# A change to a kernel

A Trainium2 kernel in Tile. Each change is traced through the code before it is run; then its result is given, and at the end why.

## The inputs

From the reference program:

~~~python
D_MODEL = 1024
BATCH = 1
SEQ = 1024
DEPTH = 1
MEM_LEN = 256
DIFF_HEADS = 8
DIFF_HEAD_DIM = 64
DIFF_V_DIM = 2 * DIFF_HEAD_DIM
DIFF_QK_WIDTH = DIFF_HEADS * 2 * DIFF_HEAD_DIM
DIFF_WIDTH = DIFF_HEADS * DIFF_V_DIM
CONV_WIDTH = D_MODEL
CONV_K = 3
MEM_HEADS = 4
MEM_HEAD_DIM = 256
MEM_WIDTH = MEM_HEADS * MEM_HEAD_DIM
N_BRANCH = 3
D_FF = 4 * D_MODEL
Q_BLOCK = 128
NORM_EPS = 1e-6
MASK_VALUE = -1e30
SPLIT_SIZES = (DIFF_QK_WIDTH, DIFF_QK_WIDTH, DIFF_WIDTH, 3 * CONV_WIDTH, MEM_WIDTH, N_BRANCH * D_MODEL)
SPLIT_POINTS = tuple(int(v) for v in np.cumsum(SPLIT_SIZES)[:-1])
PROJ_WIDTH = int(sum(SPLIT_SIZES))
kernel_name = "hybrid_diffattn_shortconv_memxattn_block"
_drawn_inputs = setup_inputs
def setup_inputs(seed: int = 0) -> dict:
    key = jax.random.key(seed)
    ks = jax.random.split(key, 26)
    f32 = jnp.float32
    L = DEPTH
    def nrm(k, shape, scale):
        return jax.random.normal(k, shape, f32) * scale
    def gain(k, shape):
        return 1.0 + 0.05 * jax.random.normal(k, shape, f32)
    return {
        'x': nrm(ks[0], (BATCH, SEQ, D_MODEL), 1.0),
        'mem': nrm(ks[1], (BATCH, MEM_LEN, D_MODEL), 1.0),
        'norm_mix_g': gain(ks[2], (L, D_MODEL)),
        'norm_mem_g': gain(ks[3], (L, D_MODEL)),
        'w_in': nrm(ks[4], (L, D_MODEL, PROJ_WIDTH), D_MODEL ** -0.5),
        'b_gate': nrm(ks[5], (L, N_BRANCH * D_MODEL), 0.1),
        'q_norm_g': gain(ks[6], (L, DIFF_HEAD_DIM)),
        'k_norm_g': gain(ks[7], (L, DIFF_HEAD_DIM)),
        'lam_q1': nrm(ks[8], (L, DIFF_HEAD_DIM), 0.1),
        'lam_k1': nrm(ks[9], (L, DIFF_HEAD_DIM), 0.1),
        'lam_q2': nrm(ks[10], (L, DIFF_HEAD_DIM), 0.1),
        'lam_k2': nrm(ks[11], (L, DIFF_HEAD_DIM), 0.1),
        'subln_g': gain(ks[12], (L, DIFF_V_DIM)),
        'w_attn_o': nrm(ks[13], (L, DIFF_WIDTH, D_MODEL), DIFF_WIDTH ** -0.5),
        'conv_w': nrm(ks[14], (L, CONV_K, CONV_WIDTH), CONV_K ** -0.5),
        'w_conv_o': nrm(ks[15], (L, CONV_WIDTH, D_MODEL), CONV_WIDTH ** -0.5),
        'w_mem_kv': nrm(ks[16], (L, D_MODEL, 2 * MEM_WIDTH), D_MODEL ** -0.5),
        'mq_norm_g': gain(ks[17], (L, MEM_HEAD_DIM)),
        'mk_norm_g': gain(ks[18], (L, MEM_HEAD_DIM)),
        'w_mem_o': nrm(ks[19], (L, MEM_WIDTH, D_MODEL), MEM_WIDTH ** -0.5),
        'w_o': nrm(ks[20], (L, D_MODEL, D_MODEL), D_MODEL ** -0.5),
        'norm_mlp_g': gain(ks[21], (L, D_MODEL)),
        'w_mlp_in': nrm(ks[22], (L, D_MODEL, D_FF), D_MODEL ** -0.5),
        'w_mlp_out': nrm(ks[23], (L, D_FF, D_MODEL), D_FF ** -0.5),
    }
def setup_inputs(seed=0):
    import zlib
    import numpy as np
    out = dict(_drawn_inputs(seed))
    spreads = {}
    factors = {'norm_mem_g': 8.0,
     'k_norm_g': 2.818,
     'lam_k1': 24.24,
     'lam_q2': 8.0,
     'subln_g': 12.867,
     'mq_norm_g': 8.0,
     'mk_norm_g': 8.0,
     'norm_mlp_g': 3.69}
    for name, (base, spread) in spreads.items():
        noise = np.random.default_rng([zlib.crc32(name.encode()), seed]).standard_normal(out[name].shape)
        drawn = base * np.exp(spread * noise) if base else spread * noise
        out[name] = __import__('jax').numpy.asarray(drawn.astype(out[name].dtype))
    for name, factor in factors.items():
        out[name] = (out[name] * factor).astype(out[name].dtype)
    return out
~~~

## The kernel

This version passes the check below. Parts that the changes do not touch are left out, as marked.

~~~python
import math
from contextlib import ExitStack
import concourse.bass as bass
import concourse.tile as tile
from concourse import mybir
from concourse.masks import make_identity
from concourse._compat import with_exitstack
F32 = mybir.dt.float32
F32R = mybir.dt.float32r
BF16 = mybir.dt.bfloat16
AF = mybir.ActivationFunctionType
ALU = mybir.AluOpType
AX = mybir.AxisListType
PSUM = bass.MemoryType.PSUM
DRAM = bass.MemoryType.DRAM
P = 128
D = 1024
S = 1024
NT = S // P
KT = D // P
HEADS = 8
HD = 64
MEM = 256
MH = 4
MHD = 256
DFF = 4096
EPS = 1e-6
MASK = -1e30
BIG = 3.0e38
LAM_INIT = 0.8 - 0.6 * math.exp(-0.3 * 0)
# ... lines 31 to 34 left out
SLOTS = {"s": 22, "m": 8, "fw": 4}
def f(ap):
    return ap.bitcast(F32)
@with_exitstack
def tile_hybrid_block(ctx: ExitStack, tc: tile.TileContext, x, mem, norm_mix_g, norm_mem_g, w_in, b_gate,
# ... lines 40 to 42 left out
    V, A, G = nc.vector, nc.scalar, nc.gpsimd
    def after(ins, prev):
        kind = mybir.DependencyInfo(mybir.DependencyClass.NoSync, mybir.DependencyReason.DATA)
        tc.add_manual_dep(ins.ins, prev.ins.name, kind, reason="order")
    class InOrder:
        def __init__(self):
            self.prev = None
        def __call__(self, ins):
            if self.prev is not None:
                after(ins, self.prev)
            self.prev = ins
            return ins
# ... lines 55 to 57 left out
        def matmul(cls, *a, **kw):
            return cls.pin(nc.tensor.matmul(*a, **kw))
        @classmethod
        def transpose(cls, *a, **kw):
            return cls.pin(nc.tensor.transpose(*a, **kw))
    pin_load = InOrder()
    def load(dst, src):
        return pin_load(nc.sync.dma_start(dst, src))
    def store(dst, src):
        return nc.scalar.dma_start(dst, src)
    x, mem, out = x[0], mem[0], out[0]
    w_in, b_gate, conv_w = w_in[0], b_gate[0], conv_w[0]
    w_attn_o, w_conv_o, w_mem_o, w_o = w_attn_o[0], w_conv_o[0], w_mem_o[0], w_o[0]
    w_mem_kv, w_mlp_in, w_mlp_out = w_mem_kv[0], w_mlp_in[0], w_mlp_out[0]
    const = ctx.enter_context(tc.tile_pool(name="const", bufs=1))
    dram = ctx.enter_context(tc.tile_pool(name="dram", bufs=1, space=DRAM))
    sm = ctx.enter_context(tc.tile_pool(name="sm", bufs=1))
    old = ctx.enter_context(ExitStack())
    pool = old.enter_context(tc.tile_pool(name="pool", bufs=1))
    psum = old.enter_context(tc.tile_pool(name="psum", bufs=2, space=PSUM))
    def slot(name, dtype=F32R, shape=(P, S), tag="s"):
        return pool.tile(list(shape), dtype, tag=tag, bufs=SLOTS[tag], name=name)
    def rowt(name, dtype=F32):
        return pool.tile([P, S], dtype, tag="e", bufs=3, name=name)
    def rawt(name, shape=(P, S)):
        return pool.tile(list(shape), F32, tag="raw", bufs=3, name=name)
    def whs(name):
        return pool.tile([P, 384], F32R, tag="wh", bufs=18, name=name)
    def small(tag, shape, dtype=F32, bufs=2):
        return pool.tile(list(shape), dtype, tag=tag, bufs=bufs, name=tag)
    def ps_mm(n=512):
        return psum.tile([P, n], F32, tag="mm", name="ps_mm")
    def ps_sc(n=S):
        return psum.tile([P, n], F32, tag="sc", name="ps_sc")
    def ps_tr():
        return psum.tile([P, 4, P], F32, tag="tr", name="ps_tr")
    ident = const.tile([P, P], F32, name="ident")
    make_identity(nc, ident)
    mask = const.tile([P, S], BF16, name="mask")
    maskf = small("sq", (P, P))
    G.memset(maskf, 0.0)
    G.affine_select(out=maskf, in_=maskf, compare_op=ALU.is_ge, fill=MASK, base=0, pattern=[[-1, P]],
                    channel_multiplier=1)
    V.memset(mask[:, 0:S - P], 0.0)
    V.tensor_copy(mask[:, S - P:S], maskf)
    mhalf = const.tile([P, 4], F32, name="mhalf")
    G.memset(mhalf, -0.5)
    warm = const.tile([P, 1], F32, name="warm")
    A.activation(warm, mhalf[:, 0:1], AF.Exp)
    def col(name, src, n):
        t = const.tile([P, n], F32, name=name)
        with nc.allow_non_contiguous_dma(reason="small gains"):
            nc.scalar.dma_start(t, src.rearrange("(k p) -> p k", p=P))
        return t
    def row(name, src, n):
        t = const.tile([P, n], F32, name=name)
        nc.scalar.dma_start(t, src.unsqueeze(0).broadcast_to([P, n]))
        return t
    last_norm = [None]
    def rstd_of(ss, n, width, tag):
        r = sm.tile([P, width], F32, tag=tag, bufs=3, name="r")
        G.tensor_scalar(r, ss, 1.0 / n, EPS, op0=ALU.mult, op1=ALU.add)
        last_norm[0] = G.tensor_tensor(out=r, in0=r, in1=mhalf[:, 0:width], op=ALU.pow)
        return r
    turn = [0]
    def split_lo(lo, raw, hi, eng=None):
        turn[0] += 1
        eng = eng or (V if turn[0] % 2 else G)
        eng.tensor_tensor(out=lo, in0=raw, in1=f(hi), op=ALU.subtract)
    def load_w(src, n, kind, eng=None):
        kt = src.shape[0] // P
        per = min((384 if kind == "wh" else S) // n, kt)
        nr = min(S // n, kt)
        sv = src.rearrange("(k p) n -> p k n", p=P)
        his, los = [], []
        for r0 in range(0, kt, nr):
            raw = rawt("raw", (P, nr, n))
            load(raw, sv[:, r0:r0 + nr, :])
            for k0 in range(0, nr, per):
                m = min(per, nr - k0)
                mk = whs if kind == "wh" else (lambda nm: slot(nm, tag=kind))
                hi, lo = (mk(nm)[:, 0:m * n].rearrange("p (k n) -> p k n", n=n) for nm in ("whi", "wlo"))
                for a in range(0, m, max(512 // n, 1)):
                    b = min(m, a + max(512 // n, 1))
                    A.copy(out=hi[:, a:b, :], in_=raw[:, k0 + a:k0 + b, :])
                    split_lo(lo[:, a:b, :], raw[:, k0 + a:k0 + b, :], hi[:, a:b, :], eng)
                for q in range(m):
                    his.append(hi[:, q, :])
                    los.append(lo[:, q, :])
        return his, los
    def mm3_steps(ps, lhs, rhs):
        n = len(lhs[0])
        for k in range(n):
            for i, (a, b) in enumerate(((0, 0), (0, 1), (1, 0))):
                T.matmul(ps, lhsT=lhs[a][k], rhs=rhs[b][k], start=k == 0 and i == 0, stop=k == n - 1 and i == 2)
                yield
    def mm3(ps, lhs, rhs):
        for _ in mm3_steps(ps, lhs, rhs):
            pass
    class ByTok:
        def __init__(self, name):
            self.name, self.z = name, {}
        def alloc(self, hf, tag="s"):
            for c in range(2):
                for kk in range(KT // 2):
                    self.z[c, hf, kk] = slot(f"{self.name}{c}{hf}{kk}", shape=(P, 2, 512), tag=tag)
        def tok(self, t):
            return [[self.z[c, t // 4, k // 2][:, k % 2, (t % 4) * P:(t % 4 + 1) * P] for k in range(KT)]
                    for c in range(2)]
        def half(self, hf):
            return [[self.z[c, hf, k // 2][:, k % 2, :] for k in range(KT)] for c in range(2)]
        def put(self, t, xn, parts=(0, 4)):
            sl = slice((t % 4) * P, (t % 4 + 1) * P)
            for k0 in parts:
                tp = ps_tr()
                for j in range(4):
                    T.transpose(tp[:, j, :], xn[:, (k0 + j) * P:(k0 + j + 1) * P], ident)
                dst = [[self.z[c, t // 4, (k0 + j) // 2][:, :, sl] for c in range(2)] for j in (0, 2)]
                for j in range(2):
                    A.copy(out=dst[j][0], in_=tp[:, 2 * j:2 * j + 2, :])
                for j in range(2):
                    V.tensor_tensor(out=dst[j][1], in0=tp[:, 2 * j:2 * j + 2, :], in1=f(dst[j][0]), op=ALU.subtract)
    class ByChan:
        def __init__(self):
            self.z = [[], []]
        def add(self, name, tags=("s", "s")):
            for c in range(2):
                self.z[c].append(slot(f"{name}{c}", tag=tags[c]))
            return self.z[0][-1], self.z[1][-1]
        def tok(self, t):
            return [[a[:, t * P:(t + 1) * P] for a in z] for z in self.z]
        def half(self, hf):
            return [[a[:, hf * 512:(hf + 1) * 512] for a in z] for z in self.z]
    def norm_rows(xt, g_row, step=D):
        ss = sm.tile([P, 1], F32, tag="ss1", bufs=3, name="ss")
        A.activation(small("osl", (P, S), BF16), xt, AF.Square, accum_out=ss)
        r = rstd_of(ss, D, 1, "r1")
        for n in range(0, D, step):
            a = xt[:, n:n + step]
            V.scalar_tensor_tensor(out=a, in0=a, scalar=r, in1=g_row[:, n:n + step], op0=ALU.mult, op1=ALU.mult)
        return xt
    def gain_row(g):
        t = slot("g_row", F32)
        load(t, g[0].unsqueeze(0).broadcast_to([P, D]))
        return t
    m_dram = dram.tile([KT, P, S], F32, name="m_dram")
    c_dram = dram.tile([KT, P, S], F32, name="c_dram")
    o_dram = dram.tile([KT, P, S], F32, name="o_dram")
    z_dram = dram.tile([3, KT, P, S], F32, name="z_dram")
    NG = DFF // 512
    sw1 = [dram.tile([D // 2, DFF // 2], F32, name=f"sw1{i}") for i in range(4)]
    sw2 = [dram.tile([DFF // 2, D // 2], F32, name=f"sw2{i}") for i in range(4)]
# ... lines 210 to 220 left out
    def load_unit(i):
        return load_w(units[i], MHD, "fw" if i % 2 else "wh")
# ... lines 223 to 233 left out
    def mem_tok(t):
        return [[memT[c][k // 4][:, k % 4, t * P:(t + 1) * P] for k in range(KT)] for c in range(2)]
    def normed(ps):
        ss = sm.tile([P, 1], F32, tag="ss1", bufs=3, name="ss")
        kn = small("qk", (P, MHD), bufs=3)
        A.activation(kn, ps, AF.Square, accum_out=ss)
        r = rstd_of(ss, MHD, 1, "r1")
        V.tensor_scalar(kn, ps, r, None, op0=ALU.mult)
        return kn
    mg = const.tile([P, 3, 2], F32, name="mg")
# ... lines 244 to 246 left out
    V.tensor_tensor(out=mg[:, 2, :], in0=mg[:, 0, :], in1=mg[:, 1, :], op=ALU.mult)
# ... lines 248 to 254 left out
    def norm_x(t):
        xt = rowt("xt")
        load(xt, x[t * P:(t + 1) * P, :])
        xns[t] = norm_rows(xt, gx_row)
    def put_x(t):
        k0 = put.get(t, 0)
        put[t] = k0 + 4
        hT.put(t, xns[t], (k0,))
# ... lines 263 to 266 left out
        wn = load_unit(2 * m + 1)
# ... lines 268 to 303 left out
    def q_proj(i):
        m, t = i // NT, i % NT
        if t == 2 and m + 1 < MH:
            wq[m + 1] = load_unit(2 * MH + m + 1)
        ps = ps_mm(MHD)
        yield from mm3_steps(ps, hT.tok(t), wq[m])
        qns[i] = normed(ps)
    def run(gen, n=None):
        while n is None or n > 0:
            try:
                next(gen)
            except StopIteration:
                return
            if n is not None:
                n -= 1
    qns = {}
    pts = {}
    def mem_av(j):
        m, hf = j // 2, j % 2
        pT = pts.pop(j)
        ps = ps_sc().rearrange("p (d n) -> p d n", d=2)
        for d in range(2):
            mm3(ps[:, d, :], [[vm[c][m][:, i, d * P:(d + 1) * P] for i in range(2)] for c in range(2)],
                [[pT[c][:, i, :] for i in range(2)] for c in range(2)])
        om = slot("om", F32, (P, 2, 512))
        A.copy(out=om, in_=ps)
        store(m_dram[2 * m:2 * m + 2, :, hf * 512:(hf + 1) * 512].rearrange("d p s -> p d s"), om)
    gqk = const.tile([P, 4], F32, name="gqk")
# ... lines 332 to 335 left out
    V.tensor_tensor(out=gqk[:, 2:3], in0=gqk[:, 0:1], in1=gqk[:, 1:2], op=ALU.mult)
# ... lines 337 to 342 left out
    ls = const.tile([P, 4], F32, name="ls")
    lv4 = lv.rearrange("p (a b) d -> p a b d", a=2)
    V.tensor_tensor(out=lw, in0=lv4[:, :, 0, :], in1=lv4[:, :, 1, :], op=ALU.mult)
    V.tensor_reduce(out=ls[:, 0:2], in_=lw, axis=AX.X, op=ALU.add)
    A.activation(ls[:, 2:4], ls[:, 0:2], AF.Exp)
    neglam = const.tile([P, 1], F32, name="neglam")
    V.tensor_tensor(out=neglam, in0=ls[:, 3:4], in1=ls[:, 2:3], op=ALU.subtract)
# ... lines 350 to 353 left out
    cw = const.tile([P, 3, KT], F32, name="cw")
    with nc.allow_non_contiguous_dma(reason="small gains"):
        for j in range(3):
            nc.scalar.dma_start(cw[:, j, :], conv_w[j].rearrange("(k p) -> p k", p=P))
    def conv_unit(c, u, c0, st):
        def post(hf, ps):
            sl = slice(hf * 512, (hf + 1) * 512)
            if u == 0:
                if hf == 0:
                    st["i"] = slot("inner", F32, tag="m")
                A.copy(out=st["i"][:, sl], in_=ps)
            elif u == 1:
                V.tensor_tensor(out=st["i"][:, sl], in0=ps, in1=st["i"][:, sl], op=ALU.mult)
                if hf == 1:
                    inner = st["i"]
                    y = st["y"] = slot("y", F32, tag="m")
                    for h0 in (0, 512):
                        A.activation(y[:, h0:h0 + 512], inner[:, h0:h0 + 512], AF.Copy, scale=cw[:, 2, c:c + 1])
                    for h0 in (0, 512):
                        for j in (1, 2):
                            z0 = max(h0, j)
                            V.scalar_tensor_tensor(out=y[:, z0:h0 + 512], in0=inner[:, z0 - j:h0 + 512 - j],
                                                   scalar=cw[:, 2 - j, c:c + 1], in1=y[:, z0:h0 + 512],
                                                   op0=ALU.mult, op1=ALU.add)
            else:
                y = st["y"]
                V.tensor_tensor(out=y[:, sl], in0=ps, in1=y[:, sl], op=ALU.mult)
                if hf == 1:
                    store(c_dram[c], y)
        return w_in[:, c0 + c * P:c0 + (c + 1) * P], post
    def gate_unit(c, b):
        z = [None]
        def post(hf, ps):
            if hf == 0:
                z[0] = slot("z", F32)
            A.copy(out=z[0][:, hf * 512:(hf + 1) * 512], in_=ps)
            if hf == 1:
                store(z_dram[b, c], z[0])
        c0 = GATE0 + b * D + c * P
        return w_in[:, c0:c0 + P], post
    def fill_steps():
        us = []
        for c in range(KT):
            st = {}
            us += [conv_unit(c, u, c0, st) for u, c0 in enumerate((XC0, GC0, GB0))]
            us += [gate_unit(c, b) for b in range(3)]
        n = len(us)
        order = [(i, hf) for i in range(n - 2) for hf in range(2)]
        order += [(i, hf) for hf in range(2) for i in (n - 2, n - 1)]
        w = {0: load_w(us[0][0], P, "fw")}
        for i, hf in order:
            if hf == 0 and i + 1 < n:
                w[i + 1] = load_w(us[i + 1][0], P, "fw")
            ps = ps_mm()
            for k, _ in enumerate(mm3_steps(ps, w[i], hT.half(hf))):
                if k == 3 * KT - 1:
                    us[i][1](hf, ps)
                yield
    def sum_jobs():
        def go(out, in_, op=ALU.bypass):
            after(G.dma_start(out, in_, accum_op=op), last_norm[0])
        a = [w_mlp_in[h * 512:(h + 1) * 512, c * 2048:(c + 1) * 2048] for c in range(2) for h in range(2)]
        b = [w_mlp_out[h * 2048:(h + 1) * 2048, d * 512:(d + 1) * 512] for h in range(2) for d in range(2)]
        for (q, t, r, s), z in ((a, sw1), ((b[0], b[2], b[1], b[3]), sw2)):
            for i, src, op in ((0, r, 0), (1, r, 0), (0, s, 1), (1, q if z is sw1 else s, 1), (2, z[0 if z is sw1 else 1], 0),
                               (2, q, 1), (3, z[2], 0), (3, t, 1)):
                if z is sw2 and (i, op) == (0, 1):
                    src = q
                go(z[i], src, ALU.add if op else ALU.bypass)
                yield
    jobs = sum_jobs()
    mT = ByChan()
    merged = [None] * KT
    srcs = {2: (w_mem_o, m_dram), 1: (w_conv_o, c_dram), 0: (w_attn_o, o_dram)}
    ready = {}
    def prep(b):
        w_src, src = srcs[b]
        z = ByChan()
        ready[b] = (load_w(w_src[:, 0:P], P, "wh"), z)
        for k in range(KT):
            z.add("x", ("fw", "fw") if k < {0: 0, 1: 2, 2: 1}[b] else ("s", "s"))
        raws = {}
        for k, hf in [(k, hf) for k in range(KT - 3) for hf in range(2)] + [(k, hf) for hf in range(2) for k in
                                                                           range(KT - 3, KT)]:
            if k not in raws:
                raws[k] = rawt("rawx")
                load(raws[k], src[k])
            sl = slice(hf * 512, (hf + 1) * 512)
            hi, lo = z.z[0][k][:, sl], z.z[1][k][:, sl]
            A.copy(out=hi, in_=raws[k][:, sl])
            split_lo(lo, raws[k][:, sl], hi, V if b < 2 else None)
    wos = [(0, 384, "wh"), (384, 384, "s"), (768, 256, "wh")]
    def load_wo(j):
        return load_w(w_o[:, wos[j][0]:wos[j][0] + wos[j][1]], wos[j][1], wos[j][2], V if j == 0 else None)
    def branch_steps(b):
        w_src = srcs[b][0]
        w, z = ready.pop(b)
        for c in range(KT):
            gt = rowt("gt")
            load(gt, z_dram[b, c])
            A.activation(gt, gt, AF.Sigmoid, bias=bg[:, b * KT + c:b * KT + c + 1])
            wn = load_w(w_src[:, (c + 1) * P:(c + 2) * P], P, "wh") if c + 1 < KT else None
            if b == 2:
                merged[c] = slot("merged", F32, tag="m")
            if c == KT - 1:
                if b:
                    prep(b - 1)
                else:
                    ready["wo"] = load_wo(0)
            if b == 0:
                mh, ml = mT.add("mT", ("fw" if c < 4 else "s", "m" if c else "s"))
            for hf in range(2):
                sl = slice(hf * 512, (hf + 1) * 512)
                ps = ps_sc(512) if hf else ps_mm()
                yield from mm3_steps(ps, w, z.half(hf))
                if b == 2:
                    V.tensor_tensor(out=merged[c][:, sl], in0=ps, in1=gt[:, sl], op=ALU.mult)
                else:
                    V.tensor_tensor(out=gt[:, sl], in0=ps, in1=gt[:, sl], op=ALU.mult)
                    G.tensor_tensor(out=merged[c][:, sl], in0=merged[c][:, sl], in1=gt[:, sl], op=ALU.add)
                if b == 0:
                    A.copy(out=mh[:, sl], in_=merged[c][:, sl])
                    V.tensor_tensor(out=ml[:, sl], in0=merged[c][:, sl], in1=f(mh)[:, sl], op=ALU.subtract)
            w = wn
    def merge_steps():
        for b in (2, 1, 0):
            yield from branch_steps(b)
    def load_head(h):
        his, los = [], []
        sv = w_in[:, 0:3 * D].rearrange("(k p) (c n) -> p k c n", p=P, c=3)
        for k0 in range(0, KT, 2):
            raw = rawt("rawh", (P, 2, 384))
            for k in range(2):
                load(raw[:, k, :].rearrange("p (c n) -> p c n", c=3),
                                  sv[:, k0 + k, :, h * P:(h + 1) * P])
            for k in range(2):
                hi, lo = whs("whh"), whs("whl")
                A.copy(out=hi, in_=raw[:, k, :])
                split_lo(lo, raw[:, k, :], hi)
                his.append(hi)
# ... lines 494 to 497 left out
    def qkv(s):
        h, t = s // NT, s % NT
        if t == 0:
            heads[h] = dict(w=load_head(h), k=[], v=[])
        hd = heads[h]
        if t % 4 == 0:
            hd["k"].append(slot("kst", shape=(P, 2, 512), tag="m"))
            hd["v"].append(slot("vst", shape=(P, 4, 2 * P), tag="m"))
        ps = ps_mm(3 * P)
        mm3(ps, hT.tok(t), hd["w"])
        qk = small("qk", (P, 4, HD), bufs=3)
        A.copy(out=qk, in_=ps[:, 0:2 * P])
        vt = hd["v"][t // 4][:, t % 4, :]
        A.copy(out=vt[:, 0:P], in_=ps[:, 2 * P:3 * P])
        V.tensor_tensor(out=vt[:, P:2 * P], in0=ps[:, 2 * P:3 * P], in1=f(vt)[:, 0:P], op=ALU.subtract)
        sq = small("sq", (P, 4, HD), bufs=2)
        G.tensor_tensor(out=sq, in0=qk, in1=qk, op=ALU.mult)
        ss = sm.tile([P, 4], F32, tag="ss4", bufs=2, name="ss4")
        V.tensor_reduce(out=ss, in_=sq, axis=AX.X, op=ALU.add)
        r = rstd_of(ss, HD, 4, "r4")
        qd = small("qd", (P, 3 * P))
        G.tensor_tensor(out=qd[:, 0:2 * P].rearrange("p (c d) -> p c d", c=4), in0=qk,
                        in1=r.unsqueeze(2).broadcast_to([P, 4, HD]), op=ALU.mult)
        stt[s] = dict(qd=qd)
    def qk_transposes(s):
        h, t = s // NT, s % NT
        st, hd = stt[s], heads[h]
        tp = ps_tr()
        for i in range(2):
            T.transpose(tp[:, i, :], st["qd"][:, i * P:(i + 1) * P], ident)
        qh, ql = small("qh", (P, 2, P), F32R), small("ql", (P, 2, P), F32R)
        kt = hd["k"][t // 4][:, :, (t % 4) * P:(t % 4 + 1) * P]
        lo, up_ = slice(0, HD), slice(HD, P)
        sides = ((lo, up_), (up_, lo))
        for c, (a, b) in enumerate(sides):
            A.copy(out=kt[a, c, :], in_=tp[a, 1, :])
            for z in (a, b):
                A.activation(qh[z, c, :], tp[a, 0, :], AF.Copy, scale=gcol[a, :])
        for c, (a, b) in enumerate(sides):
            V.tensor_tensor(out=kt[b, c, :], in0=tp[a, 1, :], in1=f(kt)[a, c, :], op=ALU.subtract)
        for c, (a, b) in enumerate(sides):
            for z in (a, b):
                V.scalar_tensor_tensor(out=ql[z, c, :], in0=tp[a, 0, :], scalar=gcol[a, :], in1=f(qh)[a, c, :],
                                       op0=ALU.mult, op1=ALU.subtract)
        st.update(qh=qh, ql=ql)
    def scores(s):
# ... lines 544 to 547 left out
        sums = st["sums"] = sm.tile([P, 4], F32, tag="sums", bufs=4, name="sums")
        negm = sm.tile([P, 2], F32, tag="negm", bufs=2, name="negm")
# ... lines 550 to 565 left out
        ratio = sm.tile([P, 1], F32, tag="ratio", bufs=2, name="ratio")
        V.scalar_tensor_tensor(out=ratio, in0=sums[:, 3:4], scalar=sums[:, 0:1], in1=neglam, op0=ALU.mult,
                               op1=ALU.mult)
# ... lines 569 to 586 left out
    def values(s):
# ... lines 588 to 597 left out
        V.scalar_tensor_tensor(out=o, in0=av[:, 1, :], scalar=r0, in1=o, op0=ALU.mult, op1=ALU.add)
        ss = sm.tile([P, 1], F32, tag="ss1", bufs=3, name="ss")
        A.activation(av[:, 2, :], o, AF.Square, accum_out=ss)
        r = rstd_of(ss, P, 1, "r1")
        V.tensor_scalar(o, o, r, None, op0=ALU.mult)
        st["o"] = o
    osl = [None]
    def o_out(s):
        h, t = s // NT, s % NT
        tp = ps_tr()
        T.transpose(tp[:, 0, :], stt.pop(s)["o"], ident)
        if t % 4 == 0:
            osl[0] = small("osl", (P, 512))
        A.activation(osl[0][:, (t % 4) * P:(t % 4 + 1) * P], tp[:, 0, :], AF.Copy, scale=sg)
        if t % 4 == 3:
            store(o_dram[h, :, (t // 4) * 512:(t // 4 + 1) * 512], osl[0])
    def chain(*gens):
        for g in gens:
            yield from g
# ... lines 617 to 625 left out
    def p_transposes(i):
        tt = i % 4
        if tt == 0:
            pts[i // 4] = [slot("pT", shape=(P, 2, 512)) for _ in range(2)]
        pT = pts[i // 4]
        p_ = ps_.pop(i)
        tp = ps_tr()
        for d in range(2):
            T.transpose(tp[:, d, :], p_[:, d * P:(d + 1) * P], ident)
        sl = slice(tt * P, (tt + 1) * P)
        A.copy(out=pT[0][:, :, sl], in_=tp[:, 0:2, :])
        V.tensor_tensor(out=pT[1][:, :, sl], in0=tp[:, 0:2, :], in1=f(pT[0])[:, :, sl], op=ALU.subtract)
    for i in range(nq):
        m, t = i // NT, i % NT
        tp = ps_tr()
        qn = qns.pop(i)
        for d in range(2):
            T.transpose(tp[:, d, :], qn[:, d * P:(d + 1) * P], ident)
        qT = [small(tag, (P, 2, P), F32R) for tag in ("qh", "ql")]
        A.copy(out=qT[0], in_=tp[:, 0:2, :])
        V.tensor_tensor(out=qT[1], in0=tp[:, 0:2, :], in1=f(qT[0]), op=ALU.subtract)
        if i == nq - 2:
            nxt = iter(())
# ... lines 649 to 652 left out
        sc = ps_sc(MEM)
        mm3(sc, [[qT[c][:, d, :] for d in range(2)] for c in range(2)],
            [[kT[c][m][:, d, :] for d in range(2)] for c in range(2)])
        negm = sm.tile([P, 1], F32, tag="negm1", bufs=2, name="negm")
        V.tensor_reduce(out=negm, in_=sc, axis=AX.X, op=ALU.max, negate=True)
        sums = sm.tile([P, 2], F32, tag="sums1", bufs=3, name="sums")
        p_ = ps_[i] = small("sq", (P, MEM))
        A.activation(p_, sc, AF.Exp, bias=negm, accum_out=sums[:, 0:1])
        V.reciprocal(sums[:, 1:2], sums[:, 0:1])
        V.tensor_scalar(p_, p_, sums[:, 1:2], None, op0=ALU.mult)
        if i:
            p_transposes(i - 1)
        run(nxt, 11 if i < nq - 2 else 10)
        if i and i % 4 == 0:
            mem_av(i // 4 - 1)
    ns = HEADS * NT
    for s in range(ns):
        if s == 0:
# ... lines 671 to 691 left out
        values(s)
        if s % 3 == 1:
            run(jobs, 1)
        run(stream, fill[3])
    run(stream, 24)
    o_out(ns - 1)
    run(stream)
    run(jobs)
    x2_dram = dram.tile([NT, P, S], F32, name="x2_dram")
    xn_dram = dram.tile([NT, P, S], F32, name="xn_dram")
    acc = [slot(f"acc{t}", F32) for t in range(NT)]
    sums2 = const.tile([P, NT, 3], F32, name="sums2")
    g2_row = gain_row(norm_mlp_g)
    def x2_norm(t):
        ss = sm.tile([P, 1], F32, tag="ss1", bufs=3, name="ss")
        V.tensor_reduce(out=ss, in_=sums2[:, t, :], axis=AX.X, op=ALU.add)
        r = rstd_of(ss, D, 1, "r1")
        xn = rowt("xn")
        V.scalar_tensor_tensor(out=xn, in0=acc[t], scalar=r, in1=g2_row, op0=ALU.mult, op1=ALU.mult)
        G.dma_start(xn_dram[t], xn)
        G.dma_start(x2_dram[t], acc[t])
    w = ready.pop("wo")
    for j, (c0, n, _) in enumerate(wos):
        for t in range(NT):
            if t == 1 and j < 2:
                wn = load_wo(j + 1)
            xs = small("qd", (P, n))
            load(xs, x[t * P:(t + 1) * P, c0:c0 + n])
            ps = ps_mm(n)
            mm3(ps, mT.tok(t), w)
            a = acc[t][:, c0:c0 + n]
            V.tensor_tensor(out=a, in0=ps, in1=xs, op=ALU.add)
            A.activation(xs, a, AF.Square, accum_out=sums2[:, t, j:j + 1])
            if j == 2:
                x2_norm(t)
        w = wn
    old.close()
    ORDER = (1, 2, 6, 5, 7, 4, 3)
    u_dram = dram.tile([8, NG, P, 2, 512], F32, name="u_dram")
    def sub(eng, out, a, b):
        eng.tensor_tensor(out=out, in0=a, in1=b, op=ALU.subtract)
    def add(eng, out, a, b):
        eng.tensor_tensor(out=out, in0=a, in1=b, op=ALU.add)
    def split(hl, raw, eng):
        A.copy(out=hl[:, 0], in_=raw)
        sub(eng, hl[:, 1], raw, f(hl)[:, 0])
    xp = ctx.enter_context(tc.tile_pool(name="xp", bufs=1, reuse_waits="tile"))
    bp = ctx.enter_context(tc.tile_pool(name="bp", bufs=1, space=PSUM, reuse_waits="tile"))
    def banks(tag):
        return bp.tile([P, 2, 512], F32, tag=tag, bufs=2, name=tag)
    def x8(name, shape):
        return xp.tile([P, *shape], F32R, tag="x", bufs=14, name=name)
    def wpair(name, n):
        return xp.tile([P, 2, 1024 // n, n], F32R, tag="wop", bufs=3, name=name)
    def raw4(name, n):
        return xp.tile([P, 1024 // n, n], F32, tag="wraw", bufs=4, name=name)
    def blk(name, tag):
        return xp.tile([P, 2, 512], F32, tag=tag, bufs={"sn": 4, "c": 6, "t": 3}[tag], name=name)
    w1v = w_mlp_in.rearrange("(h k p) (c g n) -> h c g p k n", h=2, k=4, p=P, c=2, n=256)
    seq1 = [(0, 1), (0, 2), (1, 1), (1, 2)]
    for g in range(NG):
        seq1 += [(g, 6), (g, 5), (g, 7)]
        for i, last in ((1, 4), (2, 3)):
            if 1 <= g < NG - 1:
                seq1.append((g + 1, i))
            seq1.append((g, last))
    R1, W1 = {}, {}
    def load1(n):
        if n < len(seq1):
            g, i = seq1[n]
            r = R1[n] = raw4("w1raw", 256)
            if i in (1, 2, 4):
                h, c = {1: (0, 0), 2: (1, 0), 4: (1, 1)}[i]
                load(r, w1v[h, c, g])
            else:
                load(r, sw1[{5: 0, 7: 1, 6: 2, 3: 3}[i]].rearrange("(k p) (g n) -> g p k n", p=P, n=256)[g])
    def split1(n):
        if n < len(seq1):
            t = W1[n] = wpair("w1", 256)
            split(t, R1.pop(n), V)
    X = {}
    def alloc_x(*ks):
        for i in ks:
            X[i] = [x8(f"x{i}{c}", (4, 512)) for c in "hl"]
    def put(i, t, src):
        hi, lo = (z[:, :, (t % 4) * P:(t % 4 + 1) * P] for z in X[i])
        if i in (4, 5):
            A.activation(hi, src, AF.Copy, scale=-1.0)
            V.scalar_tensor_tensor(out=lo, in0=src, scalar=-1.0, in1=f(hi), op0=ALU.mult, op1=ALU.subtract)
        else:
            A.copy(out=hi, in_=src)
            sub(V, lo, src, f(hi))
    rows = {}
    def load_rows(t):
        r = rows[t] = blk("xr", "sn")
        load(r.rearrange("p h n -> p (h n)"), xn_dram[t])
    def tps(a, b, key):
        tp = banks(key).rearrange("p h (k n) -> p h k n", k=4)
        for h, src in enumerate((a, b)):
            if src is not None:
                for k in range(4):
                    T.transpose(tp[:, h, k, :], src[:, k * P:(k + 1) * P], ident)
        return tp
    def first_half(t):
        r = rows.pop(t)
        tp = tps(r[:, 0], r[:, 1], "X" if t % 2 else "Z")
        put(1, t, tp[:, 0])
        put(2, t, tp[:, 1])
    tsum = {}
    def second_sums(t):
        ra, rb = rows.pop(t - 4), rows.pop(t)
        tt, tu = blk("tt", "t"), blk("tu", "t")
        sub(G, tt[:, 0], rb[:, 0], ra[:, 0])
        sub(V, tu[:, 0], rb[:, 1], rb[:, 0])
        sub(G, tt[:, 1], tt[:, 0], rb[:, 1])
        add(G, tu[:, 1], ra[:, 1], tt[:, 1])
        tsum[t] = rb, tt, tu
    def second_half(t):
        rb, tt, tu = tsum.pop(t)
        for (i, a), (j, b) in (((3, rb[:, 1]), (7, tu[:, 0])), ((6, tt[:, 1]), (5, tt[:, 0])), ((4, tu[:, 1]), (0, None))):
            tp = tps(a, b, "Z")
            put(i, t, tp[:, 0])
            if j:
                put(j, t, tp[:, 1])
    B = {}
    def out1(g, name, src, addend=None, sign=1):
        t = B[g, name] = blk(name, "c")
        if addend is None:
            A.activation(t, src, AF.Relu, scale=float(sign))
            V.tensor_tensor(out=t, in0=t, in1=t, op=ALU.mult)
        else:
            add(V, t, src, addend)
            V.scalar_tensor_tensor(out=t, in0=t, scalar=0.0, in1=t, op0=ALU.max if sign > 0 else ALU.min,
                                   op1=ALU.mult)
    def put_u(i, g, t):
        G.dma_start(u_dram[i, g], t)
    ps1 = {}
    def up(n):
        g, i = seq1[n]
        key = "X" if i in (1, 6, 7, 4) else "Z"
        if i in (1, 2, 5):
            ps1[g, key] = banks(key)
        ps = ps1[g, key]
        w = W1.pop(n)
        for j in range(2):
            for k in range(4):
                for q, (a, b) in enumerate(((0, 0), (0, 1), (1, 0))):
                    T.matmul(ps[:, j, :], lhsT=w[:, a, k, j * P:(j + 1) * P], rhs=X[i][b][:, k, :],
                             start=i in (1, 2, 5) and k == 0 and q == 0, stop=k == 3 and q == 2,
                             skip_group_check=True)
        if i in (1, 6, 7):
            s = B[g, "s", i] = blk("snap", "sn")
            A.copy(out=s, in_=ps)
        if i == 2:
            out1(g, "c11", ps, B.pop((g, "s", 1)))
            put_u(1, g, B[g, "c11"])
        if i == 7:
            out1(g, "c22", ps1[g, "Z"], B.pop((g, "s", 7)), -1)
            put_u(4, g, B[g, "c22"])
        if i == 4:
            out1(g, "c21", ps, sign=-1)
            put_u(2, g, B[g, "c21"])
        if i == 3:
            out1(g, "c12", ps, B.pop((g, "s", 6)))
            c11, c12, c21, c22 = (B.pop((g, c)) for c in ("c11", "c12", "c21", "c22"))
            sub(V, c22, c22, c12)
            sub(V, c12, c11, c12)
            V.scalar_tensor_tensor(out=c11, in0=c22, scalar=-1.0, in1=c11, op0=ALU.mult, op1=ALU.subtract)
            V.scalar_tensor_tensor(out=c21, in0=c21, scalar=-1.0, in1=c11, op0=ALU.mult, op1=ALU.subtract)
            for k, t in ((5, c22), (7, c12), (6, c11), (3, c21)):
                put_u(k, g, t)
    for t in range(4):
        load_rows(t)
    for n in range(4):
        load1(n)
    alloc_x(1, 2)
    split1(0)
    for t in range(4):
        first_half(t)
    split1(1)
    alloc_x(6, 5, 7, 4, 3)
    for n in range(len(seq1)):
        load1(n + 4)
        split1(n + 2)
        if n < 4:
            load_rows(n)
            load_rows(4 + n)
            second_sums(4 + n)
        up(n)
        if n < 4:
            second_half(4 + n)
    w2v = w_mlp_out.rearrange("(h g j p) (d n) -> h d g p j n", h=2, j=2, p=P, d=2)
    seq2 = [(i, g) for i in ORDER for g in range(NG)]
    R2, O2 = {}, {}
    def load2(n):
        if n < len(seq2):
            i, g = seq2[n]
            u, w = blk("uraw", "t" if n < 3 else "c"), raw4("w2raw", 512)
            R2[n] = u, w
            load(u, u_dram[i, g])
            if i in (1, 2, 3):
                h, d = {1: (0, 0), 2: (1, 0), 3: (1, 1)}[i]
                load(w, w2v[h, d, g])
            else:
                load(w, sw2[{5: 0, 7: 1, 6: 2, 4: 3}[i]].rearrange("(g j p) n -> g p j n", j=2, p=P)[g])
    def split2(n):
        if n < len(seq2):
            u, w = R2.pop(n)
            O2[n] = x8("u", (2, 2, 512)), x8("w2", (2, 2, 512))
            split(O2[n][0], u, V)
            split(O2[n][1], w, V)
    xq = {}
    def load_xr(th, d):
        for jj in range(2):
            t = xq[th, d, jj] = blk("xq", "t")
            load(t, x2_dram[th * 4 + 2 * jj:th * 4 + 2 * jj + 2, :, d * 512:(d + 1) * 512].rearrange("t p n -> p t n"))
    def put_out(th, d, jj, t, js=(0, 1)):
        for j in js:
            r = (th * 4 + 2 * jj + j) * P
            nc.sync.dma_start(out[r:r + P, d * 512:(d + 1) * 512], t[:, j, :])
    ps2, sn = {}, {}
    with tc.high_priority(offset=400):
        for n in range(3):
            load2(n)
        split2(0)
        split2(1)
    for n, (i, g) in enumerate(seq2):
        load2(n + 3)
        split2(n + 2)
        key = "X" if i in (1, 6, 7, 4) else "Z"
        if g == 0 and i in (1, 2, 5):
            ps2[key] = [banks(key) for _ in range(2)]
        ps = ps2[key]
        u, w = O2.pop(n)
        for m in range(4):
            for k in range(2):
                for q, (a, b) in enumerate(((0, 0), (0, 1), (1, 0))):
                    T.matmul(ps[m // 2][:, m % 2, :], lhsT=u[:, a, k, m * P:(m + 1) * P], rhs=w[:, b, k, :],
                             start=i in (1, 2, 5) and g == 0 and k == 0 and q == 0,
                             stop=g == NG - 1 and k == 1 and q == 2, skip_group_check=True)
            if i == 3 and g == NG - 1:
                t = sn[6][m // 2]
                sub(V, t[:, m % 2, :], t[:, m % 2, :], ps[m // 2][:, m % 2, :])
                put_out(0, 1, m // 2, t, (m % 2,))
        if g < NG - 1:
            continue
        if i in (1, 6, 7):
            sn[i] = []
            load_xr(*{1: (0, 0), 6: (0, 1), 7: (1, 1)}[i])
            for jj in range(2):
                t = blk("snap2", "sn")
                A.copy(out=t, in_=ps[jj])
                sn[i].append(t)
                xr = xq.pop((*{1: (0, 0), 6: (0, 1), 7: (1, 1)}[i], jj))
                if i == 1:
                    add(G, t, t, xr)
                else:
                    sub(V if i == 7 else G, t, xr, t)
        if i in (2, 7):
            k, th, d = (1, 0, 0) if i == 2 else (7, 1, 1)
            for jj in range(2):
                t = sn[k][jj]
                if i == 2:
                    add(V, t, ps2["Z"][jj], t)
                else:
                    sub(V, t, t, ps2["Z"][jj])
                put_out(th, d, jj, t)
        if i == 4:
            load_xr(1, 0)
            for jj in range(2):
                t = xq.pop((1, 0, jj))
                add(V, t, ps[jj], t)
                put_out(1, 0, jj, t)
_INS = ["x", "mem", "norm_mix_g", "norm_mem_g", "w_in", "b_gate", "q_norm_g", "k_norm_g", "lam_q1", "lam_k1",
        "lam_q2", "lam_k2", "subln_g", "w_attn_o", "conv_w", "w_conv_o", "w_mem_kv", "mq_norm_g", "mk_norm_g",
        "w_mem_o", "w_o", "norm_mlp_g", "w_mlp_in", "w_mlp_out"]
_OUTS = [((1, 1024, 1024), "float32")]
def kernel(**inputs):
# ... lines 970 to 976 left out
    for name in _INS:
        a = _np.ascontiguousarray(inputs[name])
        arrays[f"in_{name}_dram"] = a
        args.append(nc.dram_tensor(f"in_{name}_dram", a.shape, _mybir.dt.from_np(a.dtype), kind="ExternalInput").ap())
    for i, (shape, dtype) in enumerate(_OUTS):
        dt = _mybir.dt.from_np(_np.dtype(dtype))
        args.append(nc.dram_tensor(f"out_{i}_dram", shape, dt, kind="ExternalOutput").ap())
    with _tile.TileContext(nc, schedule_with_timeline_sim=True) as tc:
        tile_hybrid_block(tc, *args)
    r = _run(nc, [arrays], core_ids=[0])
# ... lines 987 to 989 left out
~~~

## The check

Each version is built for the chip and then run in the instruction-level simulator with its race detector on. The run must end, and the outputs must be finite and agree with the reference within bounds. A version can fail by a data race, a semaphore race, a deadlock, NaN or inf, wrong values, a read of memory that it has not written, or a refusal by the build. The simulator fills memory that was never written with NaN and refuses most reads of bytes that still belong to an earlier tile. Tile gives a tile its slot at its first write; tiles of one tag take their slots in the order in which the code first writes them, while other ready work may be reordered; a deadlock over slots is found when the kernel is built.

## Change 1, to the kernel above

~~~diff
--- before.py
+++ after.py
@@ -422,7 +422,7 @@
                 go(z[i], src, ALU.add if op else ALU.bypass)
                 yield
     jobs = sum_jobs()
-    mT = ByChan()
+    mg_dram = dram.tile([KT, P, S], F32, name="mg_dram")
     merged = [None] * KT
     srcs = {2: (w_mem_o, m_dram), 1: (w_conv_o, c_dram), 0: (w_attn_o, o_dram)}
     ready = {}
@@ -442,9 +442,6 @@
             hi, lo = z.z[0][k][:, sl], z.z[1][k][:, sl]
             A.copy(out=hi, in_=raws[k][:, sl])
             split_lo(lo, raws[k][:, sl], hi, V if b < 2 else None)
-    wos = [(0, 384, "wh"), (384, 384, "s"), (768, 256, "wh")]
-    def load_wo(j):
-        return load_w(w_o[:, wos[j][0]:wos[j][0] + wos[j][1]], wos[j][1], wos[j][2], V if j == 0 else None)
     def branch_steps(b):
         w_src = srcs[b][0]
         w, z = ready.pop(b)
@@ -458,10 +455,6 @@
             if c == KT - 1:
                 if b:
                     prep(b - 1)
-                else:
-                    ready["wo"] = load_wo(0)
-            if b == 0:
-                mh, ml = mT.add("mT", ("fw" if c < 4 else "s", "m" if c else "s"))
             for hf in range(2):
                 sl = slice(hf * 512, (hf + 1) * 512)
                 ps = ps_sc(512) if hf else ps_mm()
@@ -472,8 +465,7 @@
                     V.tensor_tensor(out=gt[:, sl], in0=ps, in1=gt[:, sl], op=ALU.mult)
                     G.tensor_tensor(out=merged[c][:, sl], in0=merged[c][:, sl], in1=gt[:, sl], op=ALU.add)
                 if b == 0:
-                    A.copy(out=mh[:, sl], in_=merged[c][:, sl])
-                    V.tensor_tensor(out=ml[:, sl], in0=merged[c][:, sl], in1=f(mh)[:, sl], op=ALU.subtract)
+                    G.dma_start(mg_dram[c][:, sl], merged[c][:, sl])
             w = wn
     def merge_steps():
         for b in (2, 1, 0):
@@ -698,33 +690,6 @@
     run(stream)
     run(jobs)
     x2_dram = dram.tile([NT, P, S], F32, name="x2_dram")
-    xn_dram = dram.tile([NT, P, S], F32, name="xn_dram")
-    acc = [slot(f"acc{t}", F32) for t in range(NT)]
-    sums2 = const.tile([P, NT, 3], F32, name="sums2")
-    g2_row = gain_row(norm_mlp_g)
-    def x2_norm(t):
-        ss = sm.tile([P, 1], F32, tag="ss1", bufs=3, name="ss")
-        V.tensor_reduce(out=ss, in_=sums2[:, t, :], axis=AX.X, op=ALU.add)
-        r = rstd_of(ss, D, 1, "r1")
-        xn = rowt("xn")
-        V.scalar_tensor_tensor(out=xn, in0=acc[t], scalar=r, in1=g2_row, op0=ALU.mult, op1=ALU.mult)
-        G.dma_start(xn_dram[t], xn)
-        G.dma_start(x2_dram[t], acc[t])
-    w = ready.pop("wo")
-    for j, (c0, n, _) in enumerate(wos):
-        for t in range(NT):
-            if t == 1 and j < 2:
-                wn = load_wo(j + 1)
-            xs = small("qd", (P, n))
-            load(xs, x[t * P:(t + 1) * P, c0:c0 + n])
-            ps = ps_mm(n)
-            mm3(ps, mT.tok(t), w)
-            a = acc[t][:, c0:c0 + n]
-            V.tensor_tensor(out=a, in0=ps, in1=xs, op=ALU.add)
-            A.activation(xs, a, AF.Square, accum_out=sums2[:, t, j:j + 1])
-            if j == 2:
-                x2_norm(t)
-        w = wn
     old.close()
     ORDER = (1, 2, 6, 5, 7, 4, 3)
     u_dram = dram.tile([8, NG, P, 2, 512], F32, name="u_dram")
@@ -739,14 +704,51 @@
     bp = ctx.enter_context(tc.tile_pool(name="bp", bufs=1, space=PSUM, reuse_waits="tile"))
     def banks(tag):
         return bp.tile([P, 2, 512], F32, tag=tag, bufs=2, name=tag)
-    def x8(name, shape):
-        return xp.tile([P, *shape], F32R, tag="x", bufs=14, name=name)
+    def x8(name, shape, dtype=F32R):
+        return xp.tile([P, *shape], dtype, tag="x", bufs=14, name=name)
     def wpair(name, n):
         return xp.tile([P, 2, 1024 // n, n], F32R, tag="wop", bufs=3, name=name)
     def raw4(name, n):
         return xp.tile([P, 1024 // n, n], F32, tag="wraw", bufs=4, name=name)
     def blk(name, tag):
-        return xp.tile([P, 2, 512], F32, tag=tag, bufs={"sn": 4, "c": 6, "t": 3}[tag], name=name)
+        return xp.tile([P, 2, 512], F32, tag=tag, bufs={"sn": 3, "c": 7}[tag], name=name)
+    def half_blk(name):
+        return xp.tile([P, 512], F32, tag="t", bufs=4, name=name)
+    wo_op = [x8(f"wo{k}", (2, 1024)) for k in range(KT)]
+    m_op = {}
+    xn = {t: blk("xn", "c") for t in range(NT)}
+    m_op[1] = [x8("mT1", (2, 2, 512)) for _ in range(2)] + [wpair("mT1", 512) for _ in range(2)]
+    m_op[0] = [x8("mT0", (2, 2, 512)) for _ in range(4)]
+    tq = {t: half_blk("t2") for t in range(4, NT)}
+    xr = {}
+    def load_m(hf, kk):
+        r = raw4("mraw", 512)
+        load(r, mg_dram[2 * kk:2 * kk + 2, :, hf * 512:(hf + 1) * 512].rearrange("k p n -> p k n"))
+        split(m_op[hf][kk], r, V)
+    def load_wo(k):
+        r = raw4("woraw", 1024)
+        load(r, w_o[k * P:(k + 1) * P, :].rearrange("p (o n) -> p o n", o=1))
+        split(wo_op[k], r[:, 0, :], V)
+    def load_x(t):
+        xr[t] = blk("xr", "sn").rearrange("p h n -> p (h n)")
+        load(xr[t], x[t * P:(t + 1) * P, :])
+    g2_row = xp.tile([P, S], F32, tag="g2", bufs=1, name="g2_row")
+    def wo_mm(ps, t, ks):
+        for h in range(2):
+            for k in ks:
+                for a, b in ((0, 0), (0, 1), (1, 0)):
+                    T.matmul(ps[:, h, :], lhsT=m_op[t // 4][k // 2][:, a, k % 2, (t % 4) * P:(t % 4 + 1) * P],
+                             rhs=wo_op[k][:, b, h * 512:(h + 1) * 512], start=k == 0 and a + b == 0,
+                             stop=k == KT - 1 and a == 1, skip_group_check=True)
+    def wo_out(t, ps):
+        x2 = xr.pop(t)
+        V.tensor_tensor(out=x2, in0=ps.rearrange("p h n -> p (h n)"), in1=x2, op=ALU.add)
+        ss = sm.tile([P, 1], F32, tag="ss1", bufs=3, name="ss")
+        xf = xn[t].rearrange("p h n -> p (h n)")
+        A.activation(xf, x2, AF.Square, accum_out=ss)
+        r = rstd_of(ss, D, 1, "r1")
+        V.scalar_tensor_tensor(out=xf, in0=x2, scalar=r, in1=g2_row, op0=ALU.mult, op1=ALU.mult)
+        G.dma_start(x2_dram[t], x2)
     w1v = w_mlp_in.rearrange("(h k p) (c g n) -> h c g p k n", h=2, k=4, p=P, c=2, n=256)
     seq1 = [(0, 1), (0, 2), (1, 1), (1, 2)]
     for g in range(NG):
@@ -781,10 +783,6 @@
         else:
             A.copy(out=hi, in_=src)
             sub(V, lo, src, f(hi))
-    rows = {}
-    def load_rows(t):
-        r = rows[t] = blk("xr", "sn")
-        load(r.rearrange("p h n -> p (h n)"), xn_dram[t])
     def tps(a, b, key):
         tp = banks(key).rearrange("p h (k n) -> p h k n", k=4)
         for h, src in enumerate((a, b)):
@@ -793,22 +791,18 @@
                     T.transpose(tp[:, h, k, :], src[:, k * P:(k + 1) * P], ident)
         return tp
     def first_half(t):
-        r = rows.pop(t)
-        tp = tps(r[:, 0], r[:, 1], "X" if t % 2 else "Z")
+        tp = tps(xn[t][:, 0], xn[t][:, 1], "X" if t % 2 else "Z")
         put(1, t, tp[:, 0])
         put(2, t, tp[:, 1])
-    tsum = {}
     def second_sums(t):
-        ra, rb = rows.pop(t - 4), rows.pop(t)
-        tt, tu = blk("tt", "t"), blk("tu", "t")
-        sub(G, tt[:, 0], rb[:, 0], ra[:, 0])
-        sub(V, tu[:, 0], rb[:, 1], rb[:, 0])
-        sub(G, tt[:, 1], tt[:, 0], rb[:, 1])
-        add(G, tu[:, 1], ra[:, 1], tt[:, 1])
-        tsum[t] = rb, tt, tu
+        ra, rb, n2 = xn[t - 4], xn[t], tq[t]
+        sub(G, ra[:, 0], rb[:, 0], ra[:, 0])
+        sub(V, rb[:, 0], rb[:, 1], rb[:, 0])
+        sub(G, n2, ra[:, 0], rb[:, 1])
+        add(G, ra[:, 1], ra[:, 1], n2)
     def second_half(t):
-        rb, tt, tu = tsum.pop(t)
-        for (i, a), (j, b) in (((3, rb[:, 1]), (7, tu[:, 0])), ((6, tt[:, 1]), (5, tt[:, 0])), ((4, tu[:, 1]), (0, None))):
+        ra, rb, n2 = xn.pop(t - 4), xn.pop(t), tq.pop(t)
+        for (i, a), (j, b) in (((3, rb[:, 1]), (7, rb[:, 0])), ((6, n2), (5, ra[:, 0])), ((4, ra[:, 1]), (0, None))):
             tp = tps(a, b, "Z")
             put(i, t, tp[:, 0])
             if j:
@@ -860,23 +854,42 @@
             V.scalar_tensor_tensor(out=c21, in0=c21, scalar=-1.0, in1=c11, op0=ALU.mult, op1=ALU.subtract)
             for k, t in ((5, c22), (7, c12), (6, c11), (3, c21)):
                 put_u(k, g, t)
+    load_m(0, 0)
+    load_wo(0)
+    load_wo(1)
+    for k in range(2, KT, 2):
+        load_m(0, k // 2)
+        load_wo(k)
+        load_wo(k + 1)
+        if k == 2:
+            load(g2_row, norm_mlp_g[0].unsqueeze(0).broadcast_to([P, D]))
+        if k >= 4:
+            for t in range(k - 4, k - 2):
+                load_x(t)
+    pss = [banks("XZ"[t % 2]) for t in range(4)]
+    for k in range(KT - 2):
+        for t in range(4):
+            wo_mm(pss[t], t, (k,))
+    for kk in range(4):
+        load_m(1, kk)
     for t in range(4):
-        load_rows(t)
-    for n in range(4):
-        load1(n)
+        wo_mm(pss[t], t, (KT - 2, KT - 1))
+        wo_out(t, pss[t])
+        load_x(t + 4)
     alloc_x(1, 2)
-    split1(0)
-    for t in range(4):
-        first_half(t)
-    split1(1)
+    for t in range(4, NT):
+        ps = banks("XZ"[t % 2])
+        wo_mm(ps, t, range(KT))
+        first_half(t - 4)
+        wo_out(t, ps)
+        second_sums(t)
+        load1(t - 4)
+        if t >= 6:
+            split1(t - 6)
     alloc_x(6, 5, 7, 4, 3)
     for n in range(len(seq1)):
         load1(n + 4)
         split1(n + 2)
-        if n < 4:
-            load_rows(n)
-            load_rows(4 + n)
-            second_sums(4 + n)
         up(n)
         if n < 4:
             second_half(4 + n)
@@ -886,7 +899,7 @@
     def load2(n):
         if n < len(seq2):
             i, g = seq2[n]
-            u, w = blk("uraw", "t" if n < 3 else "c"), raw4("w2raw", 512)
+            u, w = blk("uraw", "c"), raw4("w2raw", 512)
             R2[n] = u, w
             load(u, u_dram[i, g])
             if i in (1, 2, 3):
@@ -902,8 +915,9 @@
             split(O2[n][1], w, V)
     xq = {}
     def load_xr(th, d):
+        z = x8("xq", (2, 2, 512), F32)
         for jj in range(2):
-            t = xq[th, d, jj] = blk("xq", "t")
+            t = xq[th, d, jj] = z[:, jj]
             load(t, x2_dram[th * 4 + 2 * jj:th * 4 + 2 * jj + 2, :, d * 512:(d + 1) * 512].rearrange("t p n -> p t n"))
     def put_out(th, d, jj, t, js=(0, 1)):
         for j in js:
@@ -938,8 +952,9 @@
         if i in (1, 6, 7):
             sn[i] = []
             load_xr(*{1: (0, 0), 6: (0, 1), 7: (1, 1)}[i])
+            z = x8("snap2", (2, 2, 512), F32)
             for jj in range(2):
-                t = blk("snap2", "sn")
+                t = z[:, jj]
                 A.copy(out=t, in_=ps[jj])
                 sn[i].append(t)
                 xr = xq.pop((*{1: (0, 0), 6: (0, 1), 7: (1, 1)}[i], jj))
~~~

### Trace

1. The diff in order.
   - `mT` becomes DRAM tile `mg_dram`.
   - The old `load_wo` and `mT.add` go.
   - Branch 0 sends `merged[c][:, sl]` by `G.dma_start`.
   - The w_o projection, `acc`, `sums2` and `xn_dram` leave `pool`.
   - In `xp`: `x8` takes a dtype, `sn` goes 4→3, `c` 6→7, `t` becomes four half tiles, and `g2` is new.
   - New: `wo_op`, `m_op`, `xn`, `tq`, `load_m`, `load_wo`, `load_x`, `wo_mm`, `wo_out`.
   - `second_sums` works in place.
   - The startup schedule is new.
   - `uraw` always uses tag `c`; `xq` and `snap2` use tag `x`.

2. Space. Before: sn 16 + c 24 + t 12 = 52 KiB. After: sn 12 + c 28 + t 4×2 + g2 4 = 52 KiB. Tags x (14×8), wop (3×8) and wraw (4×4) stay, and `sums2` (96 B) goes. No growth. PSUM keeps two tags of two 2-bank tiles, 8 banks.

3. Who writes `mg_dram` before its read? `merged[c]` is [channel, token]. `G.dma_start(mg_dram[c][:, sl], merged[c][:, sl])` follows the G add for each c and half, so all 16 blocks are written by the time `run(stream)` drains. `load_m` reads `mg_dram[2*kk:2*kk+2, :, half]` through the same DRAM tile, so Tile orders it. The Trainium skill's DMA page says a queue does not order a dependent DMA and a completion wait is needed; the tracked RAW supplies that.

4. Shapes. `m_op` is [P,2,2,512] in both forms: `wpair("mT1",512)` gives [P,2,2,512]. `raw4("mraw",512)` is [P,2,512], matching `hl[:,0]`. `wo_op` is [P,2,1024], and `r[:,0,:]` is [P,1024]. The lhsT is 128×128 and the rhs 128×512 of F32R, both written by A.copy or a V subtract with F32R output. Legal.

5. Accumulation. For t=0..3 four tiles are open, but each is two banks of its own, one per h. `start` is true once per bank (k=0, a=b=0); `stop` comes at k=7, a=1. The Trainium skill's PSUM page says `first_mm` clears only its bank; no other group shares it. Closed.

6. Slots of tag x. First writes: 4 of `m_op[0]`, 8 of `wo_op`, then 2 of `m_op[1]`, 14 in all. Then X1 and X2 need 4 at `first_half(0)`. Is anything free? `m_op[0]` is last read by `wo_mm(pss[3],3,(6,7))`, before it on PE, which frees exactly 4. The scheduler draws from a free pool, so interleaved `wo_op` slots do not block. X3..X7 need 10: 8 `wo_op` and 2 `m_op[1]`, last read by `wo_mm(7)`, ahead of `second_half(4)`. Fits.

7. Tag wop: `m_op[1][2]` and `[3]` hold 2 of 3. `split1(0)` at t=6 takes the third. `split1(1)` at t=7 needs one freed by `wo_mm(7)`, already issued by then. No cycle.

8. Tag sn, 3 slots, and the pinned load chain. x0, x1, x2 fill it. `load_x(3)` waits for xr0, released by `wo_out(0)`. Does `wo_out(0)` need a load behind it? It needs `m_op[0][3]`, wo6, wo7 and g2, all loaded before x2. The `load_m(1,*)` splits precede `wo_out` in code on V and A but are not pinned and not ready, so `wo_out(0)` may go first. Then x4←x1, x5←x2, x6←x3, and x7←x4 after `wo_out(4)`. `wo_out(4)` needs `m_op[1]`, loaded before x4; `load1(0)` stands behind x7 but `wo_out(4)` does not need it. Closed.

9. Tag c: eight `xn` in 7 slots. `xn[7]` is first written by the Square of `wo_out(7)`, so it needs the slot of `xn[0]` or `xn[4]`, last read by `second_half(4)`, after `up(0)` on PE. Does that path need `xn[7]`?
   - `up(0)` needs X1 from `first_half(0..3)` and W1[0] from `split1(0)`: neither.
   - Its X bank comes free when the `wo_out(6)` add has read ps.
   - The Z bank of ps7 is freed by the add of `wo_out(7)`, which writes x2, not `xn[7]`.
   - The snap in tag sn takes xr5's or xr6's slot while xr7 waits.
   - `second_half(4)` reads xn0, xn4 and tq4, finished by `second_sums(4)`.

   So it runs; xn0 and xn4 fall free, one for `xn[7]` and one for c11 at `up(1)`. ACT must run the put copies ahead of the waiting Square; they are ready and unpinned. `second_half(7)` comes after `up(3)`, well later. No cycle.

10. Values of `second_sums`. ra0=rb0−ra0, then rb0=rb1−rb0, n2=ra0−rb1, ra1=ra1+n2. The old names tt0, tu0, tt1, tu1 map to ra0, rb0, n2, ra1, and `second_half` sends rb1→3, rb0→7, n2→6, ra0→5, ra1→4, as before. `first_half(t-4)` reads ra earlier, and tracked WARs guard the in-place writes. Full same-address overlap, not partial.

11. Banks. pss uses X,Z,X,Z. t=4 takes X after `wo_out(0)`, and `first_half(0)` takes Z after `wo_out(1)`. At t=7 X and Z are held by ps6, tp3 and tp2, ps7, each freed by reads that precede the next claim.

12. Norm. `accum_out=ss` sums 1024 squares of x2; `xf` is scratch, then overwritten by x2·r·g2. x2 goes to `x2_dram`, which `load_xr` later reads.

13. Later phase. Tag c at the last g: c11, c22, c21, c12 plus 3 `uraw` = 7. Tag x: O2 for n..n+2 is 6, plus one `xq`, plus up to three `snap2`, at most 14. The snaps s1, s6, s7 fit in 3. No `blk` with tag "t" remains. `xr = xq.pop(...)` rebinds the dict name only after `load_x` and `wo_out` are done.

14. Left-out lines around the stream cannot be checked for uses of `mT` or `wos`. The riskiest new access is `xn[7]` in seven slots, closed by `second_half(4)` reading xn0 and xn4 for the last time without needing `xn[7]`. A residual risk is the scheduler meeting a slot deadlock there or at `load_x(3)`. The forecast is a pass.

Verdict before the run: it passes the check (chance of passing: 79 in 100).

### Result

The version passed the check.

## Why change 1 passed

A near version deadlocked:

~~~text
DeadlockException: Deadlock detected!
Tile w1_16236 (needed by I-16237, InstTensorCopy from kernel.py::701) is waiting for a slot of tag 'wop' of pool 'xp' (bufs=3); all of that tag's slots are held by w1_16077, w1_16156, w1_16171.
Tile xn_15522 (needed by I-16131, InstActivation from kernel.py::748) is waiting for a slot of tag 'c' of pool 'xp' (bufs=7); all of that tag's slots are held by xn_15515, xn_15516, xn_15517, xn_15518, xn_15519, xn_15520, xn_15521.
Tile w1raw_16366 (needed by I-16367, InstDMACopy from kernel.py::65) is waiting for a slot of tag 'wraw' of pool 'xp' (bufs=4); all of that tag's slots are held by w1raw_16154, w1raw_16169, w1raw_16234, w1raw_16301.
[cut]
~~~

From that version to this one:

~~~diff
--- before.py
+++ after.py
@@ -705,6 +705,6 @@
     def banks(tag):
         return bp.tile([P, 2, 512], F32, tag=tag, bufs=2, name=tag)
-    def x8(name, shape):
-        return xp.tile([P, *shape], F32R, tag="x", bufs=14, name=name)
+    def x8(name, shape, dtype=F32R):
+        return xp.tile([P, *shape], dtype, tag="x", bufs=14, name=name)
     def wpair(name, n):
         return xp.tile([P, 2, 1024 // n, n], F32R, tag="wop", bufs=3, name=name)
@@ -881,7 +881,7 @@
         ps = banks("XZ"[t % 2])
         wo_mm(ps, t, range(KT))
+        first_half(t - 4)
         wo_out(t, ps)
         second_sums(t)
-        first_half(t - 4)
         load1(t - 4)
         if t >= 6:
@@ -916,6 +916,7 @@
     xq = {}
     def load_xr(th, d):
+        z = x8("xq", (2, 2, 512), F32)
         for jj in range(2):
-            t = xq[th, d, jj] = blk("xq", "sn")
+            t = xq[th, d, jj] = z[:, jj]
             load(t, x2_dram[th * 4 + 2 * jj:th * 4 + 2 * jj + 2, :, d * 512:(d + 1) * 512].rearrange("t p n -> p t n"))
     def put_out(th, d, jj, t, js=(0, 1)):
@@ -952,6 +953,7 @@
             sn[i] = []
             load_xr(*{1: (0, 0), 6: (0, 1), 7: (1, 1)}[i])
+            z = x8("snap2", (2, 2, 512), F32)
             for jj in range(2):
-                t = blk("snap2", "sn")
+                t = z[:, jj]
                 A.copy(out=t, in_=ps[jj])
                 sn[i].append(t)
~~~

The tightest place is tag "c": eight `xn` tiles in seven slots. `xn[7]` is first written by `A.activation(xf, x2, AF.Square, accum_out=ss)` and needs the slot of `xn[0]` or `xn[4]`, whose last reads are in `second_half(4)`, after `up(0)`. So nothing on the way to `up(0)` may need `xn[7]`.

What keeps that true is `first_half(t - 4)` standing before `second_sums(t)`. `first_half(3)` reads `xn[3]` untouched, X1 becomes complete, and `up(0)` and `second_half(4)` run.

In the near version `second_sums(t)` came first and rewrites `ra = xn[t - 4]` in place, so `first_half(3)` depended on `second_sums(7)`, which reads `xn[7]`. The cycle is: `xn[7]` waits for `second_half(4)`, that for `up(0)`, that for X1 from `first_half(3)`, that for `xn[7]`.

The message fits: `xn_15522`, needed by an InstActivation, waits while `xn_15515` to `xn_15521` hold all seven slots. Three `w1` tiles fill "wop" because no `up` consumes them, and four `w1raw` tiles fill "wraw" because `split1` finds no "wop" slot. The diff also moves `xq` and `snap2` from tag "sn" to tag "x"; those lines stand after every `up`, and the printed part of the message names no "sn" tile. The rule is Tile's, seen in code and message: a slot comes free only after its tile's last access. With slots enough, the near order would also have transposed overwritten rows; not run.

On a chip. No chip run of this version is shown, and a pass in the simulator leaves that open.

The trace in hindsight. The forecast was right. Step 9 decided it: it listed what `up(0)` needs, found `first_half(0..3)` independent of `xn[7]`, and found `second_half(4)` freeing `xn[0]`. Step 10 supplied the matching fact, "`first_half(t-4)` reads ra earlier", but used it only for values, not for the slot cycle that the opposite order makes. Step 1 is false in one detail: `sums2` was a tile of `const` and `xn_dram` a tile of `dram`, so neither leaves `pool`; nothing in the forecast rests on it. The pass settles the slot doubts of steps 8 and 9 and the doubt in step 14 about unprinted uses of `mT` or `wos`. Step 14 rested on left-out lines and said so.

To carry over. When tiles outnumber their slots and a step that reads the late tile rewrites an earlier tile in place, follow the late tile's wait back to the release it needs, and check that no reader ordered after that rewrite stands on that path.
